# A change to a kernel

A Trainium2 kernel in raw Bass. Each change is traced through the code before it is run; then its result is given, and at the end why.

## The inputs

From the reference program:

~~~python
D_MODEL = 2048
BATCH = 1
SEQ = 256
DEPTH = 1
CTX_LEN = 256
GRID_W = 64
ATTN_HEADS = 8
ATTN_HEAD_DIM = 64
ATTN_VALUE_DIM = 2 * ATTN_HEAD_DIM
ATTN_WIDTH = ATTN_HEADS * ATTN_VALUE_DIM
QK_WIDTH = 2 * ATTN_HEADS * ATTN_HEAD_DIM
ROPE_THETA = 10000.0
Q_BLOCK = 128
POOL_WINDOWS = (2, 4, 8, 16)
POOL_GROUPS = len(POOL_WINDOWS)
POOL_WIDTH = D_MODEL // 2
POOL_GROUP_DIM = POOL_WIDTH // POOL_GROUPS
N_BRANCHES = 2
D_FF = 4 * D_MODEL
EPS = 1e-6
Q_OFF = 0
K_OFF = Q_OFF + QK_WIDTH
V_OFF = K_OFF + QK_WIDTH
P_OFF = V_OFF + ATTN_WIDTH
G_OFF = P_OFF + POOL_WIDTH
IN_WIDTH = G_OFF + N_BRANCHES * D_MODEL
DEPTH_2 = 2
N_MIXERS = 3
HEAD_DIM = 64
ROPE_DIM = HEAD_DIM // 4
ROPE_THETA_2 = 500000.0
NORM_EPS = 1e-5
A_HEADS = D_MODEL // HEAD_DIM
A_KV_HEADS = A_HEADS // 8
A_GROUP = A_HEADS // A_KV_HEADS
A_WIDTH = A_HEADS * HEAD_DIM
A_KV_WIDTH = A_KV_HEADS * HEAD_DIM
A_IN = 2 * A_WIDTH + 2 * A_KV_WIDTH
A_WINDOW = 128
A_QBLOCK = 128
B_HEADS = D_MODEL // HEAD_DIM
def setup_inputs(seed=0):
    out = dict(first_inputs(seed))
    for name, value in second_inputs(seed + 1).items():
        if name != "x":
            out[name + "_2"] = value
    return out
def setup_inputs(seed=0):
    import zlib
    import numpy as np
    out = dict(_drawn_inputs(seed))
    spreads = {}
    factors = {'q_norm_w': 4.414,
     'k_norm_w': 3.638,
     'lambda_q1': 8.0,
     'lambda_q2': 3.935,
     'norm_w_2': 8.0,
     'final_norm_w_2': 2.784,
     'a_sinks_2': 8.0,
     'b_cmp_k_pos_2': 8.0,
     'b_cmp_k_w1_2': 3.632,
     'b_cmp_k_w2_2': 3.637,
     'b_cmp_v_pos_2': 6.603}
    for name, (base, spread) in spreads.items():
        noise = np.random.default_rng([zlib.crc32(name.encode()), seed]).standard_normal(out[name].shape)
        drawn = base * np.exp(spread * noise) if base else spread * noise
        out[name] = __import__('jax').numpy.asarray(drawn.astype(out[name].dtype))
    for name, factor in factors.items():
        out[name] = (out[name] * factor).astype(out[name].dtype)
    return out
~~~

## The kernel

This version passes the check below. Parts that the changes do not touch are left out, as marked.

~~~python
from contextlib import ExitStack
import concourse.bass as bass
import concourse.mybir as mybir
import numpy as np
F32, F32R, I32 = mybir.dt.float32, mybir.dt.float32r, mybir.dt.int32
ACT = mybir.ActivationFunctionType
ALU = mybir.AluOpType
AX = mybir.AxisListType
P = 128
D = 2048
KT = D // P
NW = 512
UK = 4
L = 256
T = L // P
HEADS1, VD = 8, 128
W1 = 1024
EPS1, EPS2 = 1e-6, 1e-5
LAM_INIT = 0.8 - 0.6
HD = 64
KVG = 4
HG = 8
NC = 15
# ... lines 24 to 30 stand in the diff
UNITS = _g = 0
# ... lines 32 to 48 stand in the diff
          ("a", 8), ("b", 8)]
BUILD = {}
_b = 0
# ... lines 52 to 58 stand in the diff
OUT_ORDER = [(0, 0), (0, 1), (0, 2), (1, 0), (1, 1), (1, 2), (0, 3), (1, 3)] + [(n, k) for n in (2, 3) for k in range(4)]
OUT_DONE = {6: 0, 7: 1, 11: 2, 15: 3}
NEXT_ROWS = {9: (0, 1), 10: (2, 3), 13: (4, 5)}
FLAT = {n: i for i, n in enumerate(("a_k", "a_q0", "a_q1", "a_q2", "a_q3", "b_kc", "b_vc", "b_q0", "b_q1", "b_ks", "b_kw",
                                    "b_q2", "b_q3"))}
SMALL = 19
V_NORM1, V_NORM2, V_NORM_A, V_NORM_B, V_POOL, V_SUBLN, V_KPOS, V_VPOS, V_END = 0, 16, 32, 48, 64, 72, 73, 89, 105
# ... lines 66 to 70 left out
def dit_kernel(nc, a, out):
    ctx = ExitStack()
    sb = lambda n, s, d=F32: ctx.enter_context(nc.sbuf_tensor(n, s, d))
    sem = lambda n: ctx.enter_context(nc.semaphore(n))
    v3 = lambda ap, n: ap.rearrange("p (t n) -> p t n", n=n)
    raw = sb("raw", [P, 4, UK, NW])
    whi = sb("whi", [P, 2, UK, NW], F32R)
    wlo = sb("wlo", [P, 2, UK, NW], F32R)
    xhi = sb("xhi", [P, KT, L], F32R)
    xlo = sb("xlo", [P, KT, L], F32R)
    with nc.sbuf_tensor("hhi", [P, 8, L], F32R) as hhi, nc.sbuf_tensor("hlo", [P, 8, L], F32R) as hlo:
        pass
    qkv = sb("qkv", [P, 10240])
    with nc.sbuf_tensor("front", [P, 8192], F32), nc.sbuf_tensor("ghi", [P, KT, L], F32R) as ghi, \
            nc.sbuf_tensor("glo", [P, KT, L], F32R) as glo:
        pass
    with nc.sbuf_tensor("front2", [P, 12288], F32), nc.sbuf_tensor("chi", [P, 4, L], F32R) as chi, \
            nc.sbuf_tensor("clo", [P, 4, L], F32R) as clo:
        pass
    arena = sb("arena", [P, 16384])
    res, rows, big = arena[:, 0:4096], arena[:, 4096:8192], arena[:, 8192:16384]
    res3, rows3 = v3(res, D), v3(rows, D)
    ident = sb("ident", [P, P])
    cols1 = sb("cols1", [P, P])
    cols2 = sb("cols2", [P, V_END])
    modcol = sb("modcol", [P, 64])
    scale_x, shift_x = sb("scale_x", [P, KT]), sb("shift_x", [P, KT])
# ... lines 98 to 101 left out
    mean, rstd, neghalf = sb("mean", [P, 12]), sb("rstd", [P, 12]), sb("neghalf", [P, 12])
    lam = sb("lam", [P, 8])
# ... lines 104 to 115 left out
    scale_ctx, shift_ctx = big[:, 3648:3664], big[:, 3664:3680]
    junk = big[:, 4096:6144]
# ... lines 118 to 124 left out
    cflat = sb("cflat", [P, 2 * KT + 30])
# ... lines 126 to 186 left out
    acc = ctx.enter_context(nc.psum_tensor("acc", [P, 4, NW], F32))
    turn = ctx.enter_context(nc.psum_tensor("turn", [P, 2, NW], F32))
    aux = ctx.enter_context(nc.psum_tensor("aux", [P, 2, NW], F32))
    aux_flat = aux[:, :, :].rearrange("p b n -> p (b n)")
    turn_flat = turn[:, :, :].rearrange("p b n -> p (b n)")
    raw_in = [sem(f"raw_in{i}") for i in range(4)]
    hi_ready, lo_ready = sem("hi_ready"), sem("lo_ready")
    units_used, cond_used, shared_done = sem("units_used"), sem("cond_used"), sem("shared_done")
    acc_freed = sem("acc_freed")
    turned = sem("turned")
    hi_rounded, xt_ready = sem("hi_rounded"), sem("xt_ready")
    act_chain, dve_chain = sem("act_chain"), sem("dve_chain")
    params_in, setup_turned, cols_ready = sem("params_in"), sem("setup_turned"), sem("cols_ready")
    silu_exp, modw_ready = sem("silu_exp"), sem("modw_ready")
    sumsq_ready, mean_ready, rstd_ready = sem("sumsq_ready"), sem("mean_ready"), sem("rstd_ready")
    normed, normed_act = sem("normed"), sem("normed_act")
    modcol_ready, modcol_taken = sem("modcol_ready"), sem("modcol_taken")
    modrow_ready, bias_in, c_in, rows_in = sem("modrow_ready"), sem("bias_in"), sem("c_in"), sem("rows_in")
    cond_ready, lam_done, sin_arg, sin_done = sem("cond_ready"), sem("lam_done"), sem("sin_arg"), sem("sin_done")
    lam_sum, half_set = sem("lam_sum"), sem("half_set")
    pool_in, pooled, pooled_copied = sem("pool_in"), sem("pooled"), sem("pooled_copied")
    slab_ready, slab_turned, slabT_ready = sem("slab_ready"), sem("slab_turned"), sem("slabT_ready")
    scores1, max1, exp1, attn1 = sem("scores1"), sem("max1"), sem("exp1"), sem("attn1")
    attn_turned, attnT_ready, head_out, head_done = sem("attn_turned"), sem("attnT_ready"), sem("head_out"), sem("head_done")
    head_sq = sem("head_sq")
    y_done, y_ready, head_turned, headT_ready, up_hi, up_ready = (sem(n) for n in (
        "y_done", "y_ready", "head_turned", "headT_ready", "up_hi", "up_ready"))
    x_in, squared, res_done, norm_ready = (sem(n) for n in ("x_in", "squared", "res_done", "norm_ready"))
    zeroed, q_roped, sinks_set = sem("zeroed"), sem("q_roped"), sem("sinks_set")
    gT_ready, gates_turned = sem("gT_ready"), sem("gates_turned")
    weighted, final_act, final_dve = sem("weighted"), sem("final_act"), sem("final_dve")
    masks_in, roped, dup_ready, norm_set = (sem(n) for n in ("masks_in", "roped", "dup_ready", "norm_set"))
    flat_turned, flat_copied, norm_turned, norm_copied = (sem(n) for n in (
        "flat_turned", "flat_copied", "norm_turned", "norm_copied"))
    scored, topped, sink_set, exped, weighed, summed, round_summed, taken, gate_tanh, o_ready, o_hi = (sem(n) for n in (
        "scored", "topped", "sink_set", "exped", "weighed", "summed", "round_summed", "taken", "gate_tanh", "o_ready", "o_hi"))
    probs_turned = sem("probs_turned0"), sem("probs_turned1")
    probsT_ready = sem("probsT_act"), sem("probsT_dve")
    cmp_scored, cmp_topped, cmp_exped, cmp_weighed, cmp_pT_ready, v_wide_ready = (sem(n) for n in (
        "cmp_scored", "cmp_topped", "cmp_exped", "cmp_weighed", "cmp_pT_ready", "v_wide_ready"))
    cmp_w_in, blk_ready, hid_ready = (sem(n) for n in ("cmp_w_in", "blk_ready", "hid_ready"))
# ... lines 228 to 245 stand in the diff
            count[0] += 1
            ins.then_inc(signal, 1)
            eng.wait_ge(signal, plus(count[0], count[1], i))
        def looped(per, turns):
# ... lines 250 to 253 left out
                count[0], count[1] = start + per * turns, 0
            return end
        return link, looped
    block = ctx.enter_context(nc.Block())
# ... lines 258 to 264 stand in the diff
            if n >= 4:
                before = LOADS[0:n - 3]
                if before[-1] == "plain":
# ... lines 268 to 291 stand in the diff
                    load_unit(w[k * 512:(k + 1) * 512, c0 + j * NW:c0 + (j + 1) * NW])
        def output_blocks(w):
            for n, k in OUT_ORDER:
# ... lines 295 to 301 stand in the diff
        for h in range(HEADS1):
            for k in range(4):
                load_unit(a["w_in"][k * 512:(k + 1) * 512, 2 * D + h * NW:2 * D + (h + 1) * NW])
        for j in range(4):
            for k in range(4):
                up = (a["w_b_up"], a["w_a_up"])[k // 2]
                load_unit(up[(k % 2) * 512:(k % 2 + 1) * 512, j * NW:(j + 1) * NW])
# ... lines 309 to 328 left out
        for half in range(2):
            for t, through in enumerate((final_act, final_dve)):
                cols = slice(half * W1, (half + 1) * W1)
                sp.wait_ge(through, half + 1)
                sp.dma_start(out[t * P:(t + 1) * P, cols], rows3[:, t, cols]).then_inc(out_sent, 16)
        sp.wait_ge(out_sent, 64)
    @block.gpsimd
# ... lines 336 to 342 stand in the diff
            (vec2[V_NORM2:V_NORM_A, :], a["norm_mlp_w"].rearrange("(r n) -> r n", n=P)),
            (vec2[V_NORM_A:V_POOL, :], a["norm_w"].rearrange("l (r n) -> (l r) n", n=P)),
            (vec2[V_POOL:V_SUBLN, :], a["pool_scale"].rearrange("(r n) -> r n", n=P)),
            (vec2[V_SUBLN:V_KPOS, :], a["subln_w"].rearrange("(r n) -> r n", n=P)),
            (vec2[V_KPOS:V_VPOS, :], a["kpos"].rearrange("(l two) d -> l (two d)", two=2)),
            (vec2[V_VPOS:V_END, :], a["vpos"].rearrange("(l two) d -> l (two d)", two=2)),
            (qkw[:, 0, :], a["q_norm_w"].partition_broadcast(P)), (qkw[:, 1, :], a["k_norm_w"].partition_broadcast(P)),
            (rcos, a["c_cos"]), (rsin, a["c_sin"]), (invf[:, 0, :], a["c_invf"]),
            (pos2[:, :], a["positions"].rearrange("(t p) -> p t", p=P)),
            (sinks[:, :], a["sinks"].partition_broadcast(P)),
        ] + [(lamv[:, n, :], a[f"lam{n}"].partition_broadcast(P)) for n in range(4)]
        assert len(small) == SMALL
# ... lines 355 to 360 stand in the diff
            pool.tensor_tensor(rstd_o, mean_o, neghalf[:, 0:1], ALU.pow).then_inc(rstd_ready, 1)
# ... lines 362 to 368 stand in the diff
        pool.dma_start(poolw, a["pool_w"].rearrange("g (c p) n -> p g c n", p=P)).then_inc(pool_in, 16)
        root(RMS["att1"], 12)
        with pool.Fori(0, HEADS1 - 1) as h:
            root(RMS["att1"] + 1, 12, h, 3)
            root_of_output(RMS["att1"] + 2, h)
            root_of_output(RMS["att1"] + 3, h)
        root_of_output(RMS["att1"] + 22)
        root_of_output(RMS["att1"] + 23)
        pool.wait_ge(modcol_taken, 1 + CONDITIONS1 + 8)
        pool.dma_start(ga_b, a["b_mod"][2 * D:3 * D].partition_broadcast(P)).then_inc(bias_in, 16)
        pool.dma_start(gm_b, a["b_mod"][5 * D:6 * D].partition_broadcast(P)).then_inc(bias_in, 16)
        pool.dma_start(tab[:, 0:672], a["c_masks"]).then_inc(masks_in, 16)
        pool.wait_ge(acc_freed, GROUP["wo"])
        pool.dma_start(res3, a["x"].rearrange("(t p) n -> p t n", p=P)).then_inc(x_in, 16)
        root(RMS["mlp"], 2)
        pool.wait_ge(xt_ready, BUILD["hidden"])
        pool.memset(yacc, 0.0).then_inc(zeroed, 1)
        root(RMS["a"], 2)
        at = ATTN["a"]
        pool.wait_ge(sinks_set, 1)
        for q in range(ROUNDS * at["slots"]):
# ... lines 390 to 394 left out
            to = at["prob"][q % 2].rearrange("p (c u n) -> p c u n", c=2, u=2)[:, :, :, keys]
# ... lines 396 to 413 left out
    def _(act):
        for signal in (head_sq, exp1):
            act.sem_inc(signal, 1)
        link, looped = chained(act, act_chain)
        def split_halves(first, n, i=None, per=0, loads=0):
            loads = loads or per
            for k, half in ((h // 2, h % 2) for h in range(first, first + n)):
                if k < UNITS:
                    n = LOAD_OF_UNIT[k]
                    if half == 0:
                        act.wait_ge(raw_in[n % 4], plus(16 * (n // 4 + 1), 4 * loads, i))
                    if k >= 2:
                        act.wait_ge(units_used, plus(2 * k - 3 + half, 2 * per, i))
                    on = slice(half * UK // 2, (half + 1) * UK // 2)
                    act.activation(whi[:, k % 2, on], raw[:, n % 4, on], ACT.Copy).then_inc(hi_ready, 1)
        def split(u, n, i=None, per=0, loads=0):
            split_halves(2 * u, 2 * n, i, per, loads)
        def group_done(last, i=None, per=0):
# ... lines 432 to 434 left out
        def build(g, k, dst, scale=None, shift=None, i=None, per=0):
            bank = turn[:, g % 2, :]
# ... lines 437 to 444 left out
            else:
                if g % 8 >= 2:
                    act.wait_ge(xt_ready, g - 1)
# ... lines 448 to 452 left out
        act.dma_start(ident[:, :], a["c_ident"]).then_inc(c_in, 16)
        act.dma_start(vec1[96:112, :], a["c"].rearrange("(r n) -> r n", n=P)).then_inc(c_in, 16)
        act.dma_start(vec1[112:128, :], a["c_ctx"].rearrange("(r n) -> r n", n=P)).then_inc(c_in, 16)
        act.dma_start(vec1[0:96, :], a["b_mod"].rearrange("(r n) -> r n", n=P)).then_inc(c_in, 16)
        act.wait_ge(setup_turned, 1)
# ... lines 458 to 484 stand in the diff
            act.activation(dst.rearrange("p k n -> p (k n)"), mtmp[:, n % 2, :], ACT.Copy).then_inc(hi_rounded, 1)
        def take_product(p):
            front_done(act, p)
            act.activation(front_destination(p), banks(p), ACT.Copy).then_inc(acc_freed, 1)
# ... lines 489 to 508 stand in the diff
                    if b in (2, 4):
                        copy_front_condition(2 * (quarter + 1) + (b == 4))
# ... lines 511 to 517 stand in the diff
                    act.activation(rops[:, :, :], ang, ACT.Sin)
                    act.activation(ropc[:, :, :], angk, ACT.Sin).then_inc(sin_done, 1)
                if quarter == 3 and b in (3, 4):
                    for n in range(2 * (b - 3), 2 * (b - 3) + 2):
# ... lines 522 to 531 left out
        def copy_head(h):
            act.wait_ge(head_turned, h + 1)
            act.activation(heads[:, h, :], aux[:, 1, 256:512], ACT.Copy, scale=cols2[:, V_SUBLN:V_SUBLN + 1]).then_inc(headT_ready, 1)
        def round_up(g):
            src = dT[:, 2 * g:2 * g + 2, :] if g < 4 else heads[:, 2 * g - 8:2 * g - 6, :]
# ... lines 537 to 611 left out
        def quarter(e, u0, b0, last=False):
# ... lines 613 to 671 left out
        def attention(name):
# ... lines 673 to 676 left out
            def exponentials(q):
# ... lines 678 to 682 left out
                for c in range(2):
                    for u in range(2):
# ... lines 685 to 687 left out
                        ins = act.activation(x, x, ACT.Exp, scale=-1.0, bias=m8[:, q % 2, k:k + 1],
                                             accum_out=s8[:, q % 2, k:k + 1])
# ... lines 690 to 747 left out
        def step(kind, n):
# ... lines 749 to 757 left out
            elif kind == "turn_hidden":
# ... lines 759 to 761 left out
                else:
                    for k in range(2):
                        src = aux[:, 1, k * 60:(k + 1) * 60].rearrange("p (g n) -> p g n", g=KVG)
# ... lines 765 to 794 left out
        for half in range(2):
            part = rows3[:, 0, half * W1:(half + 1) * W1]
            act.activation(part, part, ACT.Copy, scale=rstd[:, 0:1]).then_inc(final_act, 1)
    @block.vector
    def _(dve):
        dve.sem_inc(modcol_taken, 1)
        link, looped = chained(dve, dve_chain)
        bc = lambda ap, shape: ap.to_broadcast(shape)
        def split_halves(first, n, i=None, per=0):
            for k, half in ((h // 2, h % 2) for h in range(first, first + n)):
                if k < UNITS:
                    on = slice(half * UK // 2, (half + 1) * UK // 2)
                    dve.wait_ge(hi_ready, plus(2 * k + 1 + half, 2 * per, i))
                    dve.tensor_tensor(wlo[:, k % 2, on], raw[:, LOAD_OF_UNIT[k] % 4, on], whi[:, k % 2, on].bitcast(F32), ALU.subtract)\
                       .then_inc(lo_ready, 1)
        def split(u, n, i=None, per=0):
            split_halves(2 * u, 2 * n, i, per)
        def group_done(last, i=None, per=0):
# ... lines 813 to 815 left out
        def build(g, k, hi, lo, scale=None, shift=False, i=None, per=0):
            dve.wait_ge(hi_rounded, plus(g + 1, per, i))
            bank = turn[:, g % 2, :]
            flat = lambda x: x[:, k:k + 2, :].rearrange("p k n -> p (k n)")
            if shift:
                dve.tensor_tensor(flat(lo), mtmp[:, g % 2, :], flat(hi).bitcast(F32), ALU.subtract).then_inc(xt_ready, 1)
            elif scale is None:
                dve.tensor_tensor(flat(lo), bank, flat(hi).bitcast(F32), ALU.subtract).then_inc(xt_ready, 1)
            else:
# ... lines 825 to 827 left out
                ins.then_inc(xt_ready, 1)
        def left_operand_of_conditions():
            sc = silu_c[:, :, :].rearrange("p c k -> p k c")
            dve.memset(cflat[:, 2 * KT:], 0.0).then_inc(modw_ready, 1)
            dve.tensor_copy(cvec, sc).then_inc(modw_ready, 1)
        def mean_of_blocks(sums, eps):
            dve.wait_ge(sumsq_ready, sums)
            link(dve.tensor_reduce(mean[:, 0:T], sq_part, AX.X, ALU.add))
# ... lines 836 to 872 stand in the diff
            dve.wait_ge(params_in, 16 * SMALL)
            for n in range(2):
                ins = dve.tensor_tensor_reduce(out=big[:, 3680:3744], in0=lamv[:, 2 * n, :], in1=lamv[:, 2 * n + 1, :], scale=1.0,
                                               scalar=0.0, op0=ALU.mult, op1=ALU.add, accum_out=lam[:, n:n + 1])
                link(ins) if n == 0 else ins.then_inc(lam_sum, 1)
            for n in range(2):
                w = qkw[:, n, :].rearrange("p (f two d) -> p f two d", f=2, two=2)
# ... lines 880 to 900 left out
        def mean_squares(h, i):
            src = qk6[:, :, bass.ds(h * P, P)]
            link(dve.tensor_tensor(slab, src, src, ALU.mult), i)
            link(dve.tensor_reduce(mean[:, 0:12], slab.rearrange("p s (c d) -> p (s c) d", c=2), AX.X, ALU.add), i)
            dve.tensor_scalar(mean[:, 0:12], mean[:, 0:12], 1.0 / HD, EPS1, ALU.mult, ALU.add).then_inc(mean_ready, 1)
        def prepare(h, i, root):
            src = qk6[:, :, bass.ds(h * P, P)]
            dve.wait_ge(rstd_ready, root)
            link(dve.tensor_tensor(pairs_of(slab), pairs_of(src),
                                   bc(rstd[:, 0:12].rearrange("p (s c) -> p s c", c=2).unsqueeze(3), [P, 6, 2, HD]), ALU.mult), i)
            sw = sinw.rearrange("p s (f two d) -> p s f two d", f=2, two=2)
            for c in range(2):
                for two in range(2):
                    ins = dve.tensor_tensor(halves(slab2)[:, :, c, :, two, :], halves(slab)[:, :, c, :, 1 - two, :],
                                            sw[:, :, :, two, :], ALU.mult)
            link(ins, i)
# ... lines 917 to 935 stand in the diff
                    if b in (3, 5):
                        take_front_condition(2 * (quarter + 1) + (b == 5))
# ... lines 938 to 951 stand in the diff
        u0 = UNIT["att"]
        def low_up(g):
            dve.wait_ge(up_hi, g + 1)
            src = dT[:, 2 * g:2 * g + 2, :] if g < 4 else heads[:, 2 * g - 8:2 * g - 6, :]
            dve.tensor_tensor(xlo[:, 2 * g:2 * g + 2, :], src, xhi[:, 2 * g:2 * g + 2, :].bitcast(F32), ALU.subtract).then_inc(up_ready, 1)
        def head(h, i, last=False):
            def probabilities(t):
                dve.wait_ge(scores1, plus(t + 1, T, h))
                link(dve.tensor_reduce(lam[:, 0:2], turn[:, :, :], AX.X, ALU.max), i)
                dve.tensor_scalar(lam[:, 0:2], lam[:, 0:2], -(HD ** -0.5), None, ALU.mult).then_inc(max1, 1)
# ... lines 962 to 966 left out
            def output(t):
                root = RMS["att1"] + (2 if last else 3) + t
# ... lines 969 to 1010 left out
        def add_condition(b):
            dve.wait_ge(modcol_ready, 1 + CONDITIONS1 + 8 + b + 1)
            part = (ga_b, gm_b)[b // 4][:, (b % 4) * NW:(b % 4 + 1) * NW]
# ... lines 1014 to 1054 left out
        def quarter(e, u0, g0, b0, s0, last=False):
            def square(n):
                dve.wait_ge(acc_freed, plus(g0 + n + 1, 6, e))
                part = hid[:, :, n * NW:(n + 1) * NW]
# ... lines 1059 to 1071 left out
            for n in range(4):
# ... lines 1073 to 1079 left out
                part = yacc[:, :, cols]
# ... lines 1081 to 1114 left out
        def twice(src):
            src = src.rearrange("p t (g d) -> p t g d", g=KVG)
# ... lines 1117 to 1133 left out
        def attention(name):
# ... lines 1135 to 1142 left out
                dve.tensor_tensor(v3(at["half"][g], L), acc[:, 2:4, :].rearrange("p b (c n) -> p (b c) n", c=2),
                                  bc(at["norm"].unsqueeze(1), [P, 4, L]), ALU.mult).then_inc(acc_freed, 1)
# ... lines 1145 to 1196 left out
            def compressed_maxima(n):
                t = n % T
                sc = heads_cmp(cmp_p[n % 2])
# ... lines 1200 to 1207 left out
            def compressed_weights(n):
                g, t = divmod(n, T)
                sc = heads_cmp(cmp_p[n % 2])
# ... lines 1211 to 1246 left out
        def add_output(name, n):
            part = res3[:, :, n * NW:(n + 1) * NW]
# ... lines 1249 to 1322 left out
        for half in range(2):
            part = rows3[:, 1, half * W1:(half + 1) * W1]
            dve.tensor_scalar(part, part, rstd[:, 1:2], None, ALU.mult).then_inc(final_dve, 1)
    @block.tensor
    def _(pe):
        for signal, n in ((modcol_ready, 1), (slab_turned, 1)):
            pe.sem_inc(signal, n)
        def multiply(u, k, k_units, bank0, k_first=0, hi=xhi, lo=xlo, i=None, per=0, tiles=range(UK), used=True):
            for kk in tiles:
                if kk % 2 == 0:
                    pe.wait_ge(lo_ready, plus(2 * u + 1 + kk // 2, 2 * per, i))
                kt = k_first + UK * k + kk
                w_hi, w_lo = whi[:, u % 2, kk], wlo[:, u % 2, kk]
                for t in range(T):
                    bank = acc[:, bank0 + t, :]
                    tok = slice(t * P, (t + 1) * P)
                    pe.matmul(bank, hi[:, kt, tok], w_hi, start=kt == k_first, stop=False, skip_group_check=True)
                    pe.matmul(bank, hi[:, kt, tok], w_lo, start=False, stop=False, skip_group_check=True)
                    mm = pe.matmul(bank, lo[:, kt, tok], w_hi, start=False, stop=kt == k_first + UK * k_units - 1,
                                   skip_group_check=True)
                if kk % 2 == 1 and used:
                    mm.then_inc(units_used, 1)
            return mm
        def product(u0, g, k_units, k_first=0, hi=xhi, lo=xlo, built=None, i=None, per=0, g_count=0, g_per=0):
# ... lines 1347 to 1352 left out
        def condition(c, k, bank, i=None, per=0, loads=0):
            n = LOAD_OF_COND[c]
            pe.wait_ge(raw_in[n % 4], plus(16 * (n // 4 + 1), 4 * loads, i))
            for kk in range(UK):
                kt = UK * k + kk
                mm = pe.matmul(bank[32 * kk:32 * (kk + 1), :], cflat[:, 2 * kt:2 * kt + 32], raw[:, n % 4, kk],
                               start=k == 0, stop=k == 3, tile_position=(0, 32 * kk))
            mm.then_inc(cond_used, 1)
# ... lines 1361 to 1367 stand in the diff
            for s in range(4):
# ... lines 1369 to 1380 stand in the diff
            for g in pairs:
                n = (BUILD[name] if name in BUILD else name) + g
                if ready is not None:
                    ready(g)
                if n >= 2:
                    pe.wait_ge(xt_ready, plus(n - 1, per, i))
# ... lines 1387 to 1391 left out
        def built(name, i=None, per=0):
            return lambda k: pe.wait_ge(xt_ready, plus(BUILD[name] + 2 * k + 2, per, i))
        def first_group(name, build, src, hi=xhi, lo=xlo, ready=None):
# ... lines 1395 to 1412 left out
        pe.wait_ge(c_in, 64)
        pe.transpose(aux[:, 0, 0:P], vec1, ident[:, :]).then_inc(setup_turned, 1)
        pe.wait_ge(modw_ready, 2)
        for c in range(4):
            front_condition(c)
# ... lines 1418 to 1440 stand in the diff
            if quarter < 3:
# ... lines 1442 to 1456 stand in the diff
                    else:
                        pe.wait_ge(xt_ready, BUILD["mix"])
                    for c in range(2):
                        s = 2 * n + c
# ... lines 1461 to 1579 left out
        def quarter(e, u0, g0, b0, s0, first=False, last=False):
# ... lines 1581 to 1655 left out
        def multiply_out(name, i, tiles=range(UK)):
# ... lines 1657 to 1801 left out
        for kt in range(KT):
# ... lines 1803 to 1874 left out
    half = HD // 2
    inv = (f(10000.0) ** (-np.arange(0, half, 2, dtype=f) / f(half))).astype(f)
    tok = np.arange(L)
# ... lines 1878 to 1881 left out
        for tiles in (slice(0, 2), slice(2, 4)):
# ... lines 1883 to 1887 left out
    k1, k2 = np.arange(P), np.arange(L)
# ... lines 1889 to 1925 left out
~~~

## The check

Each version is built for the chip and then run in the instruction-level simulator with its race detector on. The run must end, and the outputs must be finite and agree with the reference within bounds. A version can fail by a data race, a semaphore race, a deadlock, NaN or inf, wrong values, a read of memory that it has not written, or a refusal by the build. The simulator fills memory that was never written with NaN and refuses most reads of bytes that still belong to an earlier tile.

## Change 1, to the kernel above

~~~diff
--- before.py
+++ after.py
@@ -24,7 +24,7 @@
 NEG = -1.0e30
 B_GATES = 96
 ROT = 8
-PHASES = [("front", 32, 48), ("att", 32, 8), ("up", 16, 8), ("wo", 16, 4),
+PHASES = [("front", 32, 60), ("att", 32, 8), ("up", 16, 8), ("wo", 16, 4),
           ("mlp", 128, 48), ("a_in", 20, 5), ("a_z", 16, 4), ("a_out", 16, 4), ("b_att", 29, 8), ("b_z", 16, 4),
           ("b_out", 16, 4)]
 UNIT, GROUP = {}, {}
@@ -32,17 +32,26 @@
 for _name, _nu, _ng in PHASES:
     UNIT[_name], GROUP[_name] = UNITS, _g
     UNITS, _g = UNITS + _nu, _g + _ng
+WIDE = "uqkv"
 FRONT = [("u", 0), ("u", 1), ("k", 0), ("k", 1), ("q", 0), ("q", 1), ("v", 0), ("v", 1)]
 FRONT_COLS = {"q": 0, "k": W1, "v": 2 * W1, "u": 3 * W1}
+WIDE_PRODUCTS = [(b, name, j, rows, (j, rows) == (1, int(name in "kv"))) for b, name in enumerate(WIDE)
+                 for rows in range(2 if name in "kv" else 1) for j in range(2)]
+FRONT_PRODUCTS = [(b, name, j, rows, rows == int(name in "kv")) for b, (name, j) in enumerate(FRONT)
+                  for rows in range(2 if name in "kv" else 1)]
+PRODUCTS = [(4 * part + p[0],) + p[1:] for part in range(2) for p in WIDE_PRODUCTS] + \
+           [(8 * quarter + p[0],) + p[1:] for quarter in range(1, 4) for p in FRONT_PRODUCTS]
+WIDE_CONDITIONS = {1: 1, 3: 1, 7: 2, 13: 2, 15: 2, 17: 2, 19: 2}
 FRONT_CONDITIONS = (1, 1, 2, 2, 2, 0, 0, 0)
-FRONT_PRODUCTS = [(b, rows) for b, (name, _) in enumerate(FRONT) for rows in range(2 if name in "kv" else 1)]
 CONDITIONS1 = 8
 COND = {"front": 0, "att": 32, "up": 64, "wo": 80}
-CONDITIONS_FIRST = 8
-CONDITIONS_AT = [n for _ in range(3) for n in FRONT_CONDITIONS] + 8 * [0] + 64 * [1]
+CONDITIONS_FIRST = 4
+CONDITIONS_AT = 8 * [0] + 2 * list(FRONT_CONDITIONS) + 8 * [0] + 64 * [1]
+CONDITIONS_LOADED = {u + 2: n for u, n in enumerate(CONDITIONS_AT) if u >= 8}
+CONDITIONS_LOADED.update({1: 1, 2: 1, 3: 2, 5: 2, 6: 2, 7: 2, 8: 2})
 LOADS = CONDITIONS_FIRST * ["mod"]
 for _u in range(UNITS):
-    LOADS += ["plain"] + (CONDITIONS_AT[_u - 2] * ["mod"] if 2 <= _u < len(CONDITIONS_AT) + 2 else [])
+    LOADS += ["plain"] + CONDITIONS_LOADED.get(_u, 0) * ["mod"]
 LOAD_OF_UNIT = [n for n, kind in enumerate(LOADS) if kind == "plain"]
 LOAD_OF_COND = [n for n, kind in enumerate(LOADS) if kind == "mod"]
 BUILDS = [("front", 16), ("mix", 8), ("mlp", 8), ("hidden", 32),
@@ -52,7 +61,7 @@
 for _name, _nb in BUILDS:
     BUILD[_name] = _b
     _b += _nb
-RMS = {"rows": 0, "att1": 1, "mlp": 25, "a": 26, "b": 27, "final": 28}
+RMS = {"rows": 0, "ctx": 1, "att1": 2, "mlp": 26, "a": 27, "b": 28, "final": 29}
 ATTN = {"a": {"slots": 2, "halves": 2, "slot0": 0, "round0": 0, "group0": 0, "z": "a_z", "out": "a_out"},
         "b": {"slots": 4, "halves": 1, "slot0": 16, "round0": 8, "group0": KVG, "z": "b_z", "out": "b_out"}}
 ROUNDS = 8
@@ -228,18 +237,18 @@
     gelu_x, gelu_arg, gelu_tanh, gelu_done, hT_turned, hT_ready, cmp_out, cmp_stored = (sem(n) for n in (
         "gelu_x", "gelu_arg", "gelu_tanh", "gelu_done", "hT_turned", "hT_ready", "cmp_out", "cmp_stored"))
     gated, fin_in, out_sent = sem("gated"), sem("fin_in"), sem("out_sent")
+    eighths = lambda x: x.rearrange("p k (c d) -> p (k c) d", c=2)
     def front_destination(p):
-        b, rows = FRONT_PRODUCTS[p % 12]
-        name, j = FRONT[b]
+        _, name, j, rows, _ = PRODUCTS[p]
         return front_out[name, rows][:, :, j * NW:(j + 1) * NW]
     def front_done(eng, p):
-        (quarter, n) = divmod(p, 12)
-        b, rows = FRONT_PRODUCTS[n]
-        if FRONT[b][0] in "kv" and rows == 0:
-            before = [c for c, r in FRONT_PRODUCTS[:n] if r == 0 and FRONT[c][0] in "kv"]
-            eng.wait_ge(shared_done, 4 * quarter + len(before) + 1)
+        u, *_, last = PRODUCTS[p]
+        if last:
+            eng.wait_ge(units_used, 2 * u + 2)
         else:
-            eng.wait_ge(units_used, 2 * (8 * quarter + b) + 2)
+            eng.wait_ge(shared_done, sum(not x[4] for x in PRODUCTS[:p + 1]))
+    def front_pair(n):
+        return (n % 2, n // 2) if n < 4 else (n // 2 % 2, 2 * (n // 4) + n % 2)
     def chained(eng, signal):
         count = [0, 0]
         def link(ins, i=None):
@@ -258,7 +267,7 @@
     @block.sync
     def _(sp):
         count = {"load": 0, "plain": 0, "mod": 0}
-        def load(kind, src, narrow=False):
+        def load(kind, src, narrow=False, to=None):
             n = count["load"]
             assert LOADS[n] == kind
             count["load"], count[kind] = n + 1, count[kind] + 1
@@ -268,24 +277,28 @@
                     sp.wait_ge(lo_ready, 2 * before.count("plain"))
                 else:
                     sp.wait_ge(cond_used, before.count("mod"))
-            to = raw[:, n % 4].rearrange("p k (c n) -> p (k c) n", n=P) if narrow else raw[:, n % 4]
-            sp.dma_start(to, src.rearrange("(k p) n -> p k n", p=P)).then_inc(raw_in[n % 4], 16)
+            place = raw[:, n % 4]
+            if narrow:
+                place = place.rearrange("p k (c n) -> p (k c) n", n=P)
+            elif to is not None:
+                place = to(place)
+            sp.dma_start(place, src.rearrange("(k p) n -> p k n", p=P)).then_inc(raw_in[n % 4], 16)
         def load_condition():
             c = count["mod"]
             k, b = c % 4, c // 4
             if c < COND["att"]:
-                c0 = (0 if b % 2 else D) + b // 2 * NW
+                c0 = k // 2 * D + b * 256
+                return load("mod", a["w_mod"][k % 2 * W1:(k % 2 + 1) * W1, c0:c0 + 256], to=eighths)
             elif c < COND["up"]:
                 c0 = 3 * D + (b - 8) * NW
             else:
                 c0 = (2 * D, 5 * D)[(b - 16) // 4] + b % 4 * NW
             load("mod", a["w_mod"][k * 512:(k + 1) * 512, c0:c0 + NW])
-        def load_unit(src, narrow=False):
+        def load_unit(src, narrow=False, to=None):
             u = count["plain"]
-            load("plain", src, narrow)
-            if 2 <= u < len(CONDITIONS_AT) + 2:
-                for _ in range(CONDITIONS_AT[u - 2]):
-                    load_condition()
+            load("plain", src, narrow, to)
+            for _ in range(CONDITIONS_LOADED.get(u, 0)):
+                load_condition()
         def column_blocks(w, blocks, c0=0):
             for j in range(blocks):
                 for k in range(4):
@@ -295,7 +308,11 @@
                 load_unit(w[k * 512:(k + 1) * 512, n * NW:(n + 1) * NW])
         for _ in range(CONDITIONS_FIRST):
             load_condition()
-        for quarter in range(4):
+        for part in range(2):
+            for name in WIDE:
+                c0 = FRONT_COLS[name]
+                load_unit(a["w_in"][part * 256:(part + 1) * 256, c0:c0 + W1], to=lambda x: x.rearrange("p (k c) n -> p k (c n)", k=2))
+        for quarter in range(1, 4):
             for name, j in FRONT:
                 c0 = FRONT_COLS[name] + j * NW
                 load_unit(a["w_in"][quarter * 512:(quarter + 1) * 512, c0:c0 + NW])
@@ -336,7 +353,6 @@
     def _(pool):
         pool.memset(neghalf[:, :], -0.5).then_inc(half_set, 1)
         pool.dma_start(res3, a["x"].rearrange("(t p) n -> p t n", p=P)).then_inc(rows_in, 16)
-        pool.dma_start(rows3, a["ctx"].rearrange("(t p) n -> p t n", p=P)).then_inc(rows_in, 16)
         small = [
             (sel[:, :], a["c_sel"]),
             (vec2[V_NORM1:V_NORM2, :], a["norm_attn_w"].rearrange("(r n) -> r n", n=P)),
@@ -355,6 +371,8 @@
         for dst, src in small:
             slow = {"allow_slow_non_contiguous": True} if dst.dtype == I32 else {}
             pool.dma_start(dst, src, **slow).then_inc(params_in, 16)
+        pool.wait_ge(raw_in[3], 16)
+        pool.dma_start(rows3, a["ctx"].rearrange("(t p) n -> p t n", p=P)).then_inc(rows_in, 16)
         pool.wait_ge(half_set, 1)
         def root_of_output(n, i=None):
             pool.wait_ge(mean_ready, plus(n + 1, 3, i))
@@ -362,7 +380,8 @@
         def root(n, width, i=None, per=0):
             pool.wait_ge(mean_ready, plus(n + 1, per, i))
             pool.tensor_tensor(rstd[:, 0:width], mean[:, 0:width], neghalf[:, 0:width], ALU.pow).then_inc(rstd_ready, 1)
-        root(RMS["rows"], 4)
+        root(RMS["rows"], 2)
+        root(RMS["ctx"], 4)
         pool.wait_ge(turned, BUILD["mix"])
         pool.dma_start(band, a["c_band"]).then_inc(pool_in, 16)
         pool.wait_ge(pooled, 4)
@@ -458,27 +477,30 @@
         act.activation(cols1[:, :], aux[:, 0, 0:P], ACT.Copy).then_inc(cols_ready, 1)
         act.wait_ge(cols_ready, 1)
         act.activation(silu_c[:, :, :].rearrange("p c k -> p (c k)"), cols1[:, 96:128], ACT.Silu).then_inc(silu_exp, 1)
-        act.wait_ge(rows_in, 32)
-        for i in range(4):
-            if i > 0:
-                act.wait_ge(sumsq_ready, i)
-            act.activation(junk, arena[:, i * D:(i + 1) * D], ACT.Square, accum_out=lam[:, 4 + i:5 + i]).then_inc(sumsq_ready, 1)
+        def sum_squares(rows):
+            act.wait_ge(rows_in, 16 * rows + 16)
+            for i in (2 * rows, 2 * rows + 1):
+                if i > 0:
+                    act.wait_ge(sumsq_ready, i)
+                act.activation(junk, arena[:, i * D:(i + 1) * D], ACT.Square, accum_out=lam[:, 4 + i:5 + i]).then_inc(sumsq_ready, 1)
+        sum_squares(0)
         def copy_front_condition(m):
             act.wait_ge(cond_used, 4 * m + 4)
             act.wait_ge(modcol_ready, 1 + m)
             act.activation(modrow1, aux[:, 0, :], ACT.Copy).then_inc(modrow_ready, 1)
         def front_build(n):
-            quarter, rows, pair = n // 4, n // 2 % 2, n % 2
+            rows, pair = front_pair(n)
             scale, shift = ((scale_x, shift_x), (scale_ctx, shift_ctx))[rows]
-            dst = (xhi[:, 4 * quarter + 2 * pair:4 * quarter + 2 * pair + 2, :], chi[:, 2 * pair:2 * pair + 2, :])[rows]
+            local = 2 * (pair % 2)
+            dst = (xhi[:, 2 * pair:2 * pair + 2, :], chi[:, local:local + 2, :])[rows]
             act.wait_ge(turned, n + 1)
-            act.wait_ge(cond_ready, quarter + 1)
+            act.wait_ge(cond_ready, pair + 1)
             if n >= 2:
                 act.wait_ge(xt_ready, n - 1)
-            if rows:
-                act.wait_ge(units_used, 16 * quarter)
+            if rows and n >= 4:
+                act.wait_ge(units_used, 16 * (n // 4))
             for c in range(2):
-                kt = 4 * quarter + 2 * pair + c
+                kt = 2 * pair + c
                 ins = act.activation(mtmp[:, n % 2, c * L:(c + 1) * L], turn[:, n % 2, c * L:(c + 1) * L], ACT.Identity,
                                      scale=scale[:, kt:kt + 1], bias=shift[:, kt:kt + 1])
             link(ins)
@@ -489,20 +511,37 @@
         copy_front_condition(0)
         act.wait_ge(setup_turned, 2)
         act.activation(cols2[:, :], turn[:, 0, 0:V_END], ACT.Copy).then_inc(cols_ready, 1)
+        front_build(0)
+        split(0, 2)
+        take_product(0)
+        take_product(1)
+        split(2, 1)
+        sum_squares(1)
+        take_product(2)
+        take_product(3)
+        split(3, 1)
+        front_build(1)
+        for p in range(4, 8):
+            take_product(p)
+        split(4, 1)
         copy_front_condition(1)
-        front_build(0)
-        split_halves(0, 1)
-        front_build(1)
-        split_halves(1, 3)
-        for quarter in range(4):
+        for p in range(8, 11):
+            take_product(p)
+        front_build(2)
+        take_product(11)
+        split(5, 2)
+        front_build(3)
+        copy_front_condition(2)
+        split(7, 1)
+        copy_front_condition(3)
+        split(8, 1)
+        front_build(4)
+        front_build(5)
+        split(9, 1)
+        for quarter in range(1, 4):
             for b in range(8):
                 u = 8 * quarter + b
-                products = [12 * quarter + p for p, (c, _) in enumerate(FRONT_PRODUCTS) if c == b]
-                if quarter == 0 and len(products) == 2:
-                    take_product(products[0])
                 split(u + 2, 1)
-                if quarter == 0:
-                    take_product(products[-1])
                 if b < 2:
                     front_build(4 * quarter + 2 + b)
                 if quarter < 3:
@@ -511,7 +550,7 @@
                     if b == 6:
                         for n in range(2):
                             front_build(4 * (quarter + 1) + n)
-                if quarter == 1 and b == 0:
+                if quarter == 2 and b == 0:
                     act.wait_ge(lam_sum, 1)
                     act.activation(lam[:, 2:4], lam[:, 0:2], ACT.Exp).then_inc(lam_done, 1)
                     act.wait_ge(sin_arg, 1)
@@ -836,37 +875,40 @@
             dve.tensor_scalar(mean[:, 0:T], mean[:, 0:T], 1.0 / D, eps, ALU.mult, ALU.add).then_inc(mean_ready, 1)
         dve.wait_ge(silu_exp, 1)
         left_operand_of_conditions()
-        dve.wait_ge(sumsq_ready, 4)
-        dve.tensor_scalar(mean[:, 0:4], lam[:, 4:8], 1.0 / D, EPS1, ALU.mult, ALU.add).then_inc(mean_ready, 1)
-        dve.wait_ge(rstd_ready, 1)
-        for i in range(4):
-            part = arena[:, i * D:(i + 1) * D]
-            dve.tensor_scalar(part, part, rstd[:, i:i + 1], None, ALU.mult).then_inc(normed, 1)
+        def norm_rows(rows):
+            two = slice(2 * rows, 2 * rows + 2)
+            dve.wait_ge(sumsq_ready, 2 * rows + 2)
+            dve.tensor_scalar(mean[:, two], lam[:, 4 + 2 * rows:6 + 2 * rows], 1.0 / D, EPS1, ALU.mult, ALU.add).then_inc(mean_ready, 1)
+            dve.wait_ge(rstd_ready, rows + 1)
+            for i in (2 * rows, 2 * rows + 1):
+                part = arena[:, i * D:(i + 1) * D]
+                dve.tensor_scalar(part, part, rstd[:, i:i + 1], None, ALU.mult).then_inc(normed, 1)
+        norm_rows(0)
         mc = modcol[:, :].rearrange("p (s c) -> p c s", c=2)
         def take_front_condition(m):
-            quarter, shift = divmod(m, 2)
-            at = (0 if shift else 32) + 8 * quarter
+            k0, k1 = 2 * m, 2 * m + 2
             dve.wait_ge(modcol_ready, 1 + m + 1)
-            dve.tensor_copy(modcol[:, at:at + 8], aux[:, 1, 0:8]).then_inc(modcol_taken, 1)
-            if shift:
-                k0, k1 = 4 * quarter, 4 * quarter + 4
-                dve.wait_ge(modcol_taken, 1 + m + 1)
-                dve.wait_ge(cols_ready, 2)
-                for c, (sc, sh) in enumerate(((scale_x, shift_x), (scale_ctx, shift_ctx))):
-                    link(dve.tensor_tensor(sc[:, k0:k1], mc[:, c, 16 + k0:16 + k1], cols1[:, 16 + k0:16 + k1], ALU.add))
-                    link(dve.scalar_tensor_tensor(sc[:, k0:k1], sc[:, k0:k1], 1.0, cols2[:, V_NORM1 + k0:V_NORM1 + k1], ALU.add,
-                                                  ALU.mult))
-                    ins = dve.tensor_tensor(sh[:, k0:k1], mc[:, c, k0:k1], cols1[:, k0:k1], ALU.add)
-                ins.then_inc(cond_ready, 1)
+            dve.tensor_copy(modcol[:, :].rearrange("p (h s) -> p h s", h=2)[:, :, 4 * m:4 * m + 4],
+                            aux[:, 1, 0:8].rearrange("p (h s) -> p h s", h=2)).then_inc(modcol_taken, 1)
+            dve.wait_ge(modcol_taken, 1 + m + 1)
+            dve.wait_ge(cols_ready, 2)
+            for c, (sc, sh) in enumerate(((scale_x, shift_x), (scale_ctx, shift_ctx))):
+                link(dve.tensor_tensor(sc[:, k0:k1], mc[:, c, 16 + k0:16 + k1], cols1[:, 16 + k0:16 + k1], ALU.add))
+                link(dve.scalar_tensor_tensor(sc[:, k0:k1], sc[:, k0:k1], 1.0, cols2[:, V_NORM1 + k0:V_NORM1 + k1], ALU.add,
+                                              ALU.mult))
+                ins = dve.tensor_tensor(sh[:, k0:k1], mc[:, c, k0:k1], cols1[:, k0:k1], ALU.add)
+            ins.then_inc(cond_ready, 1)
         def front_build(n):
-            to = 2 * (n % 2) + (0 if n // 2 % 2 else 4 * (n // 4))
-            hi, lo = (chi, clo) if n // 2 % 2 else (xhi, xlo)
+            rows, pair = front_pair(n)
+            to = 2 * (pair % 2) if rows else 2 * pair
+            hi, lo = (chi, clo) if rows else (xhi, xlo)
             dve.wait_ge(hi_rounded, n + 1)
             flat = lambda x: x[:, to:to + 2, :].rearrange("p k n -> p (k n)")
             dve.tensor_tensor(flat(lo), mtmp[:, n % 2, :], flat(hi).bitcast(F32), ALU.subtract).then_inc(xt_ready, 1)
         def add_product(p):
             front_done(dve, p)
-            dve.wait_ge(acc_freed, p - 11)
+            before = max(n for n, x in enumerate(PRODUCTS[:p]) if x[1:4] == PRODUCTS[p][1:4])
+            dve.wait_ge(acc_freed, max(before + 1, 12))
             dst = front_destination(p)
             dve.tensor_tensor(dst, banks(p), dst, ALU.add).then_inc(acc_freed, 1)
         def tables():
@@ -917,19 +959,42 @@
             link(dve.tensor_tensor(pairs_of(slab), pairs_of(slab), bc(cosw.unsqueeze(2), [P, 6, 2, HD]), ALU.mult), i)
             dve.tensor_tensor(slab, slab, slab2, ALU.add).then_inc(slab_ready, 1)
         take_front_condition(0)
+        front_build(0)
+        split(0, 3)
+        norm_rows(1)
+        split(3, 1)
+        front_build(1)
+        split(4, 1)
         take_front_condition(1)
-        front_build(0)
-        split_halves(0, 1)
-        front_build(1)
-        split_halves(1, 3)
-        for quarter in range(4):
+        front_build(2)
+        split(5, 1)
+        add_product(12)
+        add_product(13)
+        split(6, 1)
+        front_build(3)
+        add_product(14)
+        add_product(15)
+        split(7, 1)
+        add_product(16)
+        take_front_condition(2)
+        for p in range(17, 20):
+            add_product(p)
+        split(8, 1)
+        add_product(20)
+        take_front_condition(3)
+        add_product(21)
+        front_build(4)
+        add_product(22)
+        front_build(5)
+        add_product(23)
+        split(9, 1)
+        for quarter in range(1, 4):
             for b in range(8):
-                products = [12 * quarter + p for p, (c, _) in enumerate(FRONT_PRODUCTS) if c == b]
-                if quarter and len(products) == 2:
+                products = [12 * quarter + 12 + p for p, x in enumerate(FRONT_PRODUCTS) if x[0] == b]
+                if len(products) == 2:
                     add_product(products[0])
                 split(8 * quarter + b + 2, 1)
-                if quarter:
-                    add_product(products[-1])
+                add_product(products[-1])
                 if b < 2:
                     front_build(4 * quarter + 2 + b)
                 if quarter < 3:
@@ -938,14 +1003,14 @@
                     if b == 6:
                         for n in range(2):
                             front_build(4 * (quarter + 1) + n)
-                if quarter == 0 and b == 4:
+                if quarter == 1 and b == 5:
                     tables()
-                if quarter == 1 and b == 1:
+                if quarter == 2 and b == 1:
                     dve.wait_ge(lam_done, 1)
                     link(dve.tensor_tensor(lam[:, 4:5], lam[:, 2:3], lam[:, 3:4], ALU.subtract))
                     link(dve.tensor_scalar(lam[:, 5:6], lam[:, 4:5], LAM_INIT, None, ALU.add))
                 if quarter == 3 and b == 5:
-                    dve.wait_ge(acc_freed, 12 * quarter + 8)
+                    dve.wait_ge(acc_freed, 12 * quarter + 20)
                     mean_squares(0, None)
                 if quarter == 3 and b == 6:
                     prepare(0, None, RMS["att1"] + 1)
@@ -1361,7 +1426,15 @@
         def front_condition(c):
             if c % 4 == 0:
                 pe.wait_ge(modrow_ready, c // 4)
-            condition(COND["front"] + c, c % 4, aux[:, 0, :])
+            n = LOAD_OF_COND[c]
+            which, half = c % 4 // 2, c % 2
+            pe.wait_ge(raw_in[n % 4], 16 * (n // 4 + 1))
+            for kk in range(8):
+                kt, strip = 8 * half + kk, kk % 4
+                mm = pe.matmul(aux[32 * strip:32 * (strip + 1), 0, which * 256:(which + 1) * 256], cflat[:, 2 * kt:2 * kt + 32],
+                               eighths(raw[:, n % 4])[:, kk], start=half == 0 and kk < 4, stop=half == 1 and kk >= 4,
+                               tile_position=(0, 32 * strip))
+            mm.then_inc(cond_used, 1)
         def front_columns(m):
             pe.wait_ge(modrow_ready, m + 1)
             pe.wait_ge(modcol_taken, 1 + m)
@@ -1369,12 +1442,15 @@
                 mm = pe.matmul(aux[:, 1, 2 * s:2 * s + 2], modrow1[:, s * P:(s + 1) * P], sel[:, P:P + 2], start=True, stop=True)
             mm.then_inc(modcol_ready, 1)
         def front_rows(n):
-            quarter, src, pair = n // 4, (res3, rows3)[n // 2 % 2], n % 2
+            rows, pair = front_pair(n)
+            src = (res3, rows3)[rows]
+            if n < 2:
+                pe.wait_ge(normed, 2 * n + 2)
             if n >= 2:
                 pe.wait_ge(xt_ready, n - 1)
             for k in range(2):
                 for t in range(T):
-                    kt = 4 * quarter + 2 * pair + k
+                    kt = 2 * pair + k
                     mm = pe.transpose(turn[:, n % 2, k * L + t * P:k * L + (t + 1) * P], src[:, t, kt * P:(kt + 1) * P], ident[:, :])
             mm.then_inc(turned, 1)
         def turn_rows(name, src, pairs=range(8), i=None, per=0, ready=None):
@@ -1418,23 +1494,43 @@
         pe.wait_ge(params_in, 16 * SMALL)
         front_columns(0)
         pe.transpose(turn[:, 0, 0:V_END], vec2[0:V_END, :], ident[0:V_END, 0:V_END]).then_inc(setup_turned, 1)
-        for c in range(4):
-            front_condition(4 + c)
-        pe.wait_ge(normed, 4)
         pe.wait_ge(cols_ready, 2)
         front_rows(0)
-        front_rows(1)
-        front_columns(1)
-        next_condition = 8
-        for p, (quarter, (b, rows)) in enumerate((q, x) for q in range(4) for x in FRONT_PRODUCTS):
-            shared, u = FRONT[b][0] in "kv", 8 * quarter + b
+        next_condition = 4
+        for p, (u, name, j, rows, last) in enumerate(PRODUCTS[:24]):
             if p >= 2:
                 pe.wait_ge(acc_freed, p - 1)
+            part, bank0 = p // 12, 2 * (p % 2)
+            hi, lo = (chi, clo) if rows else (xhi, xlo)
+            pe.wait_ge(xt_ready, 2 * part + rows + 1)
+            for k in range(2):
+                pe.wait_ge(lo_ready, 2 * u + k + 1)
+                kt = 2 * part + k
+                w_hi, w_lo = whi[:, u % 2, 2 * k + j], wlo[:, u % 2, 2 * k + j]
+                for t in range(T):
+                    bank, tok = acc[:, bank0 + t, :], slice(t * P, (t + 1) * P)
+                    pe.matmul(bank, hi[:, kt, tok], w_hi, start=k == 0, stop=False, skip_group_check=True)
+                    pe.matmul(bank, hi[:, kt, tok], w_lo, start=False, stop=False, skip_group_check=True)
+                    mm = pe.matmul(bank, lo[:, kt, tok], w_hi, start=False, stop=k == 1, skip_group_check=True)
+            if last:
+                mm.then_inc(units_used, 2)
+            else:
+                mm.then_inc(shared_done, 1)
+            for _ in range(WIDE_CONDITIONS.get(p, 0)):
+                front_condition(next_condition)
+                next_condition += 1
+            if p in (8, 16, 20):
+                front_columns((8, 16, 20).index(p) + 1)
+            if p in (3, 10, 13, 21, 22):
+                front_rows((3, 10, 13, 21, 22).index(p) + 1)
+        for p, (quarter, (b, name, _, rows, last)) in enumerate(((q, x) for q in range(1, 4) for x in FRONT_PRODUCTS), 24):
+            u = 8 * quarter + b
+            pe.wait_ge(acc_freed, p - 1)
             for part in range(2):
                 pe.wait_ge(xt_ready, 4 * quarter + 2 * rows + part + 1)
                 hi, lo, k_first = (chi, clo, 0) if rows else (xhi, xlo, 4 * quarter)
-                mm = multiply(u, 0, 1, 2 * (p % 2), k_first, hi, lo, tiles=(2 * part, 2 * part + 1), used=rows == shared)
-            if shared and rows == 0:
+                mm = multiply(u, 0, 1, 2 * (p % 2), k_first, hi, lo, tiles=(2 * part, 2 * part + 1), used=last)
+            if not last:
                 mm.then_inc(shared_done, 1)
             if b < 2:
                 front_rows(4 * quarter + 2 + b)
@@ -1442,15 +1538,15 @@
                 if (b, rows) == (6, 0):
                     front_rows(4 * (quarter + 1))
                     front_rows(4 * (quarter + 1) + 1)
-                if rows == shared:
+                if last:
                     if b in (3, 5):
                         front_columns(2 * (quarter + 1) + (b == 5))
                     for _ in range(FRONT_CONDITIONS[b]):
                         front_condition(next_condition)
                         next_condition += 1
-            elif rows == shared and b in (3, 4):
+            elif last and b in (3, 4):
                 pe.wait_ge(pool_in, 16)
-                pe.wait_ge(acc_freed, 12 * quarter + 2)
+                pe.wait_ge(acc_freed, 12 * quarter + 14)
                 for n in range(2 * (b - 3), 2 * (b - 3) + 2):
                     if n >= 2:
                         pe.wait_ge(pooled_copied, n - 1)
~~~

### Trace

**1. Hunks in order.**
- Constants: GROUP front goes from 48 to 60; `PRODUCTS`, `WIDE_PRODUCTS`, `CONDITIONS_LOADED` and RMS "ctx" are new.
- `front_destination`, `front_done`, `front_pair`, `eighths`: destinations and waits on units_used and shared_done.
- SP: wide units (2 row tiles × 1024 columns) and wide conditions (8 × 256) go into `raw`.
- Pool: the ctx DMA (rows_in) now follows `pool.wait_ge(raw_in[3], 16)`; two roots replace one.
- ACT: squares split by rows, builds of `xhi`/`chi`, explicit order of takes and splits.
- DVE: norms split, modcol taken in halves, 8 increments of cond_ready, adds from product 12.
- PE: conditions in aux bank 0, products in acc, rows in turn, shifted acc_freed constants.

**2. Do load and condition counts agree?** LOADS begins mod×4, u0, u1, mod, u2, mod, u3, mod×2, u4, u5, mod×2, u6, mod×2, u7, mod×2, u8, mod×2, u9. That is 4+12=16 conditions by u8. Keys 10 to 14 and 18 to 22 add 8 each, giving 32 = `COND["att"]`. `WIDE_CONDITIONS` sums to 12, so PE consumes 16 and then 16 more. The counts agree.

**3. Do the wide views fit?** A slot [P,4,512] seen as "p (k c) n -> p k (c n)" with k=2 is [P,2,1024], the source shape. Row tile k, column half j lies at 2k+j, which PE reads as `whi[:, u % 2, 2 * k + j]`. Split half k covers tiles 2k and 2k+1, so `lo_ready >= 2*u+k+1` covers it. Conditions see [P,8,256]; kt=8·half+kk reaches 15, and `cflat` columns 30:62 end at its width 62.

**4. Does a start in aux bank 0 damage the other half?** which=0 runs halves 0 and 1 before which=1 starts. The later start clears bits over the bank and quadrant but not data, as the Trainium skill's PSUM page states, and group 0 is complete by then. Each strip starts once (kk<4, half 0), then accumulates. For m=0, s=0,1 give shift and s=2,3 give scale. The `h=2` view of modcol puts them at 4m:4m+4 and 32+4m, matching `mc[:, c, 16 + k0...]`.

**5. junk against chi.** `chi` and `clo` are placed after 12288 floats where arena begins, hence at `big[:, 4096:6144]`, exactly `junk`. `sum_squares(1)` now follows build 0, but build 0 writes xhi/xlo, not chi/clo. Build 1 writes chi after `turned >= 2`; PE's `front_rows(1)` needs `normed >= 4`, and DVE got there through `sumsq_ready >= 4`. The junk writes are finished, so this place is ordered.

**6. Can the first part deadlock?** ACT builds 0, splits u0 and u1, and takes p0, p1. Unit 2 needs units_used 1 and 2; p1 gives 2. Squares 2 and 3 follow, then p2, p3. After p3, PE needs normed 4: DVE did split(0,3), whose unit 2 ACT has already split, then `norm_rows(1)`. Pool's root ctx needs mean_ready 2. Build 1 follows, and p4..p7 have xt_ready up to 2. Conditions 6 and 7 use loads 10 (cond_used 5) and 11 (lo_ready 6), both available. The path advances.

**7. A middle stretch and the end.** `front_columns(1)` after p8 needs modrow_ready 2, which copy 1 supplies before take 8. `front_rows(2)` after p10 needs acc_freed 9, from take 8. Build 2 has cond_ready 2 from DVE. p12 needs xt_ready 3; unit 6 needs units_used 10, from p13. p15 needs acc_freed 14, from DVE's add 13. c10 needs load 17, lo_ready 12. Copy 2 gets cond_used 12. c14 after p19 needs load 23, lo_ready 16, after DVE's split 7. Copy 3 gets 16, columns 3 after p20, rows 4 and 5 after p21 and p22, and split 9 needs units_used 16 from p23. No cycle.

**8. Later quarters.** Build 6 overwrites chi only after `units_used >= 16`, all eight wide units. m=4,5 supply cond_ready 5 and 6 before builds 8 and 9. `add_product(24)` waits for 13, the add of product 12. The constants 56 and 50 are the old 44 and 38 plus 12. Tables move to quarter 1, b=5, ahead of ACT's lam_sum wait in quarter 2. Whether left-out lines wait on cond_ready or shared_done by absolute value is not visible.

**9. Roots.** The ctx root rewrites `rstd[:, 0:2]` after mean_ready 2, which DVE raises behind the norms that read it; VectorE's queue is strict FIFO. The same inputs give the same values. RMS att1=2 makes head 0 wait for mean_ready 3, the third increment.

**10. rows_in: what can meet the wait for 16?** Before, both row DMAs fed one wait: `act.wait_ge(rows_in, 32)`. Now ACT runs `act.wait_ge(rows_in, 16 * rows + 16)`, with rows=0 waiting for 16. Pool issues the x DMA with `.then_inc(rows_in, 16)`, then the small DMAs, then waits `raw_in[3] >= 16`, then issues ctx with `.then_inc(rows_in, 16)`.

Does anything finish the x DMA before ctx is issued? `raw_in[3]` counts SP's load 3, a different transfer. No Pool wait on rows_in exists in the printed lines, and `half_set` comes later. ACT's earlier waits on c_in, setup_turned and cols_ready do not hold Pool back either. Both transfers can be in flight while ACT waits for 16.

The Trainium skill's DMA page says each of 16 engines posts its own +1 and that two in-flight DMAs sharing a semaphore let an intermediate threshold pass early. It also says DMAs on one queue are not ordered in completion. For example, 12 increments from x plus 4 from ctx satisfy 16, and Square reads `arena[:, 0:2048]` before all of x has landed. Being first on the same queue does not close this. DVE's scaling of x and PE's transposes rest on that same wait.

**11. Do neighbouring semaphores show the same weakness?** c_in is awaited only at 64 and params_in only at its total. `raw_in` has one semaphore per slot, each reload gated by consumption. band and poolw share pool_in, but poolw is issued after `pooled >= 4`. The rows_in wait is the one printed intermediate threshold over two ungated transfers.

**12. Weighing.** Arithmetic, layouts, the chi/junk alias and engine order trace through. The fault found is the rows_in threshold of 16, met by increments of either DMA; it is early and independent of the later phases. A data race on x would be its consequence. The remaining doubt is whether the detector treats the two Pool DMAs as ordered, since x is issued well before ctx. The forecast is a semaphore race on rows_in.

Verdict before the run: it fails with a semaphore race (chance of passing: 36 in 100).

### Result

The version failed with a semaphore race.

~~~text
SemaphoreRace: Activation (I-1074) waits for semaphore $130 rows_in >= 16, which can be met by Pool (I-926) (incremented it to 16) and also by Pool (I-947) (incremented it to 32): on hardware the wait may pass after either.
~~~

## Trying a fix

Step 10 found it: I-926 is Pool's x transfer, I-947 its ctx transfer, I-1074 the first Square behind the wait for 16. A repair must put ctx's increments after x's sixteen; a Pool wait on `rows_in` does so and keeps both counts.

~~~diff
--- before.py
+++ after.py
@@ -373,4 +373,5 @@
             pool.dma_start(dst, src, **slow).then_inc(params_in, 16)
         pool.wait_ge(raw_in[3], 16)
+        pool.wait_ge(rows_in, 16)
         pool.dma_start(rows3, a["ctx"].rearrange("(t p) n -> p t n", p=P)).then_inc(rows_in, 16)
         pool.wait_ge(half_set, 1)
~~~

Pool now issues ctx only after all sixteen increments of x, so the wait for 16 has one source and the wait for 32 needs both transfers. The new wait depends only on x, issued earlier without any wait, so it adds no cycle. Load 7's increment of `raw_in[3]` follows `cond_used >= 4`, hence load 3's. What remains is a second fault hidden by this stop, in left-out lines or the rewritten front. Chance of passing: 77 in 100.

The patched version passed the check.

The pass confirms that ordering ctx after x makes the wait for 16 unambiguous and that no second fault shows; the patched version was not run on a chip. It is a cure with more order than needed: the transfers fill disjoint memory, and their overlap is given up. "the first Square behind the wait for 16" is unsupported: the message says only that I-1074 "waits". The sentence "A repair must put ctx's increments after x's sixteen" is too strict: a semaphore of its own for ctx, or issuing ctx after ACT's wait for 16, would also end this race.

## Why change 1 failed

Rule, from the Trainium skill's DMA page: while two DMAs that share a semaphore are both in flight, a wait on that semaphore for less than the total of their increments, here 32, does not prove that either has landed. Before change 1, `act.wait_ge(rows_in, 32)` awaited the total of both row transfers.

A chip could be harmed: 12 increments from x and 4 from ctx make 16 while parts of x are missing, and Square reads stale bytes (not run).

The trace in hindsight. Step 10 decided it, and 12 + 4 = 16 recounts correctly. One detail there is false: "ACT's earlier waits on c_in". The printed ACT code only increments `c_in`; `pe.wait_ge(c_in, 64)` is on PE, and ACT reaches it through `setup_turned`. The finding is unaffected. Step 1 has a false detail as well, "GROUP front goes from 48 to 60": the front's count in `PHASES` does, while `GROUP["front"]` stays 0 and `GROUP["att"]` goes from 48 to 60.

The load order, 16 conditions by u8, 32 in all, lo_ready 12 and 16, and the constants 56 and 50 recount correctly. Step 8 rightly left the unseen waits open.

The result settles the doubt in step 12: for the wait for 16, the checker does not accept the issue order of these two Pool DMAs as the order of their increments of `rows_in`. The trace named no second fault, and the pass of the patched version bears out steps 6 and 7 on deadlock in the simulator.

To carry over. Where a wait asks for only part of the total that several DMAs give one semaphore, as after a change that splits one wait for the total, check that each DMA it does not count is issued after that wait, or after the completion of the counted ones has been awaited, or else give each its own semaphore.
